# A change to a kernel

A Trainium2 kernel in raw Bass. Each change is traced through the code before it is run; then its result is given, and at the end why.

## The inputs

From the reference program:

~~~python
D_MODEL = 1024
BATCH = 1
SEQ = 1024
DEPTH = 1
CHUNK = 64
A_HEADS = 8
A_KV_HEADS = 2
A_HEAD_DIM = 64
A_GROUP = A_HEADS // A_KV_HEADS
A_WINDOW = 128
A_WIN_CHUNKS = A_WINDOW // CHUNK
A_KEYS = A_WIN_CHUNKS * CHUNK
B_HEADS = 4
B_HEAD_DIM = 128
CONV_WIDTH = 4
PEER_HEADS = 8
N_KEYS = 128
N_EXPERTS = N_KEYS * N_KEYS
PEER_QUERY_DIM = 256
PEER_TOPK = 16
PEER_TOKEN_BLOCK = 128
LN_EPS = 1e-5
NORM_EPS = 1e-6
DN_ALPHA = (2 * DEPTH) ** 0.25
DN_BETA = (8 * DEPTH) ** -0.25
A_Q_W = A_HEADS * A_HEAD_DIM
A_KV_W = A_KV_HEADS * A_HEAD_DIM
B_W = B_HEADS * B_HEAD_DIM
MIX_WIDTH = A_Q_W + B_W
IN_WIDTHS = (A_Q_W, A_KV_W, A_KV_W, 3 * B_W, B_W, B_HEADS, B_HEADS)
IN_PROJ_W = sum(IN_WIDTHS)
IN_SPLITS = tuple(int(s) for s in np.cumsum(IN_WIDTHS)[:-1])
kernel_name = 'hybrid_swa_gdn_peer_deepnorm'
_drawn_inputs = setup_inputs
def setup_inputs(seed: int = 0) -> dict:
    key = jax.random.key(seed)
    ks = jax.random.split(key, 20)
    f32 = jnp.float32
    L = DEPTH
    nrm = jax.random.normal
    x = nrm(ks[0], (BATCH, SEQ, D_MODEL), f32)
    ln_in_g = 1.0 + 0.02 * nrm(ks[1], (D_MODEL,), f32)
    ln_in_b = 0.02 * nrm(ks[2], (D_MODEL,), f32)
    col_scale = np.concatenate([np.ones(A_Q_W + A_KV_W), np.full(A_KV_W, DN_BETA),
                                np.ones(2 * B_W), np.full(B_W, DN_BETA),
                                np.ones(B_W + 2 * B_HEADS)]).astype(np.float32)
    w_in = nrm(ks[3], (L, D_MODEL, IN_PROJ_W), f32) * (D_MODEL ** -0.5) * jnp.asarray(col_scale)
    conv_w = nrm(ks[4], (L, CONV_WIDTH, 3 * B_W), f32) * (CONV_WIDTH ** -0.5)
    a_sinks = nrm(ks[5], (L, A_HEADS), f32)
    b_a_log = jnp.log(jax.random.uniform(ks[6], (L, B_HEADS), f32, minval=1.0, maxval=16.0))
    dt = jnp.exp(jax.random.uniform(ks[7], (L, B_HEADS), f32, minval=math.log(1e-3), maxval=math.log(1e-1)))
    b_dt_bias = dt + jnp.log(-jnp.expm1(-dt))
    b_norm_w = 1.0 + 0.02 * nrm(ks[8], (L, B_HEAD_DIM), f32)
    w_out = nrm(ks[9], (L, MIX_WIDTH, D_MODEL), f32) * (MIX_WIDTH ** -0.5) * DN_BETA
    ln1_g = 1.0 + 0.02 * nrm(ks[10], (L, D_MODEL), f32)
    ln1_b = 0.02 * nrm(ks[11], (L, D_MODEL), f32)
    w_query = nrm(ks[12], (L, D_MODEL, PEER_HEADS * PEER_QUERY_DIM), f32) * (D_MODEL ** -0.5)
    sub_keys = nrm(ks[13], (L, PEER_HEADS, 2, N_KEYS, PEER_QUERY_DIM // 2), f32) * ((PEER_QUERY_DIM // 2) ** -0.5)
    expert_u = nrm(ks[14], (L, N_EXPERTS, D_MODEL), f32) * (D_MODEL ** -0.5)
    expert_v = nrm(ks[15], (L, N_EXPERTS, D_MODEL), f32) * DN_BETA
    ln2_g = 1.0 + 0.02 * nrm(ks[16], (L, D_MODEL), f32)
    ln2_b = 0.02 * nrm(ks[17], (L, D_MODEL), f32)
    return {'x': x, 'ln_in_g': ln_in_g, 'ln_in_b': ln_in_b, 'w_in': w_in, 'conv_w': conv_w,
            'a_sinks': a_sinks, 'b_a_log': b_a_log, 'b_dt_bias': b_dt_bias, 'b_norm_w': b_norm_w,
            'w_out': w_out, 'ln1_g': ln1_g, 'ln1_b': ln1_b, 'w_query': w_query, 'sub_keys': sub_keys,
            'expert_u': expert_u, 'expert_v': expert_v, 'ln2_g': ln2_g, 'ln2_b': ln2_b}
def setup_inputs(seed=0):
    import zlib
    import numpy as np
    out = dict(_drawn_inputs(seed))
    spreads = {}
    factors = {'a_sinks': 4.608, 'b_norm_w': 3.216, 'ln2_g': 2.858, 'ln2_b': 2.874}
    for name, (base, spread) in spreads.items():
        noise = np.random.default_rng([zlib.crc32(name.encode()), seed]).standard_normal(out[name].shape)
        drawn = base * np.exp(spread * noise) if base else spread * noise
        out[name] = __import__('jax').numpy.asarray(drawn.astype(out[name].dtype))
    for name, factor in factors.items():
        out[name] = (out[name] * factor).astype(out[name].dtype)
    return out
~~~

## The kernel

This version passes the check below. Parts that the changes do not touch are left out, as marked.

~~~python
import concourse.bass as bass
from concourse import mybir
from collections import namedtuple
from contextlib import ExitStack
import numpy as np
P = 128
S = 1024
D = 1024
T = S // P
KD = D // P
CHUNK = 64
AH, AKV, AD = 8, 2, 64
BH, BD = 4, 128
TAPS = 4
PH, NK, TOPK = 8, 128, 16
SLOTS = PH * TOPK
NCQ = AH * AD // P
NCONV = 3 * BH
NZ = BH
IN_W = 2824
AV, CONV0, Z0 = NCQ, NCQ + 1, NCQ + 1 + NCONV
NPROJ = Z0 + NZ
# ... lines 23 to 28 left out
NV = 8
# ... lines 30 to 43 left out
    at = {n: half + half % 2 for n, half in vector.items() if n < 23}
# ... lines 45 to 51 left out
LATE_MIX = phase(list(range(7, 23)) + list(range(31, 37)),
                 [1, 2, 4, 5, 7, 8, 10, 11, 12, 13, 15, 15, 16, 17, 18, 20, 25, 26, 27, 28, 29, 30])
LATE_MIX_PE = tensor_phase(LATE_MIX, **route_phase(21, 2), n35=31)
NEXT_MIX = phase(list(range(23)) + list(range(31, 37)),
                 [31, 33, 34, 35, 36, 37, 38, 39, 40, 41, 43, 44, 45, 46, 47, 48, 49, 51, 51, 53, 55, 56, 57,
                  61, 61, 63, 63, 63, 63])
NEXT_MIX_PE = tensor_phase(NEXT_MIX, **route_phase(59, 2))
FIRST_TAIL = phase(range(37, 50), [33, 34, 38, 40, 42, 44, 46, 48, 50, 52, 54, 60, 61])
FIRST_TAIL_PE = {48: 60, 49: 62}
MIX = phase(list(range(23)) + list(range(31, 37)),
            [7, 9, 11, 13, 15, 17, 19, 21, 23, 25, 27, 29, 31, 33, 35, 36, 37, 39, 39, 41, 43, 45, 47,
             53, 55, 57, 59, 61, 63])
MIX_PE = tensor_phase(MIX, **route_phase(49, 1))
TAIL = phase(range(37, 50), [1, 3, 10, 14, 18, 20, 22, 26, 28, 30, 32, 50, 52])
TAIL_PE = {48: 51, 49: 54}
FOLD_SLOT, FOLDS = 1, 2
SUM_AT, ROWS_AT = 4, 6
# ... lines 69 to 81 stand in the diff
ALPHA = 2.0 ** 0.25
NEG = -1.0e30
FAR = 1.0e30
CONST_COLS = {}
_at = 0
for _name, _n in (("ident", P), ("upto", P), ("after", P), ("decay_mask", P), ("ones", 1), ("chunk_of", 2),
                  ("level", 6 * P), ("ident_a", P), ("dist", 192), ("iota50", 50), ("iota_first", NFIRST)):
    CONST_COLS[_name] = (_at, _at + _n)
    _at += _n
NCONST = _at
def pieces(table, half):
    halves = table if isinstance(table, dict) else dict(enumerate(table))
    return [n for n in sorted(halves) if halves[n] == half]
def units_beside(n):
    if n < 0:
        return range(NCHUNK, NCHUNK + AHEAD)
    first = NCHUNK + AHEAD + sum(BESIDE[:n])
    return range(first, first + BESIDE[n])
def constant_table():
    t = np.zeros((P, NCONST), np.float32)
    def put(name, a):
        lo, hi = CONST_COLS[name]
        t[:, lo:hi] = a.reshape(a.shape[0], -1)
    r = np.arange(P)
    same = (r[:, None] // CHUNK) == (r[None, :] // CHUNK)
# ... lines 107 to 111 left out
    put("chunk_of", np.stack([r // CHUNK == c for c in range(2)], 1).astype(np.float32))
# ... lines 113 to 130 left out
def build(nc, consts, x, ln_in_g, ln_in_b, w_in, conv_w, a_sinks, b_a_log, b_dt_bias, b_norm_w, w_out,
# ... lines 132 to 135 left out
    with ctx:
        def sb(name, shape, dt=fp32, c=ctx):
            return c.enter_context(nc.sbuf_tensor(name, shape, dt))
# ... lines 139 to 142 left out
        s_act = sem("s_act")
        s_pool = sem("s_pool")
        C = sb("C", [P, NCONST])
        def const(name):
            lo, hi = CONST_COLS[name]
            return C[:, lo:hi]
        ident = const("ident")
        banks = [ctx.enter_context(nc.psum_tensor(f"bank{i}", [P, 1024], fp32)) for i in range(4)]
        proj_dram = nc.dram_tensor("proj_dram", (P, NPROJ, S), fp32).ap()
        h_dram = nc.dram_tensor("h_dram", (T, P, D), fp32).ap()
        ak_dram = nc.dram_tensor("ak_dram", (P, CHUNK + S), fp32).ap()
        gates = sb("gates", [P, 2, T, BH])
        w_dram = nc.dram_tensor("w_dram", (P, 2 * PH * P), fp32).ap()
        wq = sb("wq", [P, KD, 2 * PH * P])
        s_wq = sem("s_wq")
        U = sb("U", [P, NU, D])
        V = sb("V", [P, NV, D])
        ZH = sb("ZH", [P, 32 * NSTEP + NSTEP - 1 + D])
        Zb, hx = ZH[:, 0:32 * NSTEP + NSTEP - 1], ZH[:, 32 * NSTEP + NSTEP - 1:]
        z_columns = ZH[:, NSTEP - 1:NSTEP - 1 + 32 * NSTEP].rearrange("p (b s j c) -> p b s j c", b=2, s=4, j=4)
        turned_keys = ZH[:, 0:2 * PH * NK].rearrange("p (i n) -> p i n", n=NK)
        raw_keys = U[:, 6:8, :].rearrange("p a (i n) -> p (a i) n", n=P)
        wbuf = U[:, 0:4, :].rearrange("p b (k n) -> p b k n", n=P)
        ybuf = U[:, 4, 0:768].rearrange("p (b n) -> p b n", b=2)
# ... lines 167 to 172 stand in the diff
        p_tap0 = [sem(f"p_tap0{u}") for u in range(2)]
        p_conv = [sem(f"p_conv{u}") for u in range(2)]
        p_stored = [sem(f"p_stored{u}") for u in range(2)]
        s_keys = sem("s_keys")
        s_keys_ps = sem("s_keys_ps")
        XB = 4
        s_small = sem("s_small")
        s_x_free = [sem(f"s_x_free{u}") for u in range(XB)]
        s_tr_free = [sem(f"s_tr_free{u}") for u in range(2)]
        a = ExitStack()
        scope[0] = a
        bc = sb("bc", [P, 2 * D], c=a)
        xin = sb("xin", [P, XB, D], c=a)
        nhalf = sb("nhalf", [P, 8], c=a)
        zpad = sb("zpad", [P, CHUNK], c=a)
        nl = sb("nl", [P, T * BH], c=a)[:, :]
        st = sb("st", [P, XB, 18], c=a)
        wab = sb("wab", [P, KD, 8], c=a)
# ... lines 191 to 200 left out
        s_hT_ps = [sem(f"s_hT_ps{u}") for u in range(2)]
        s_hT = sem("s_hT")
        s_cw_ps = sem("s_cw_ps")
        s_cw = sem("s_cw")
        s_ab_ps = sem("s_ab_ps")
        s_abT = sem("s_abT")
        s_ab_tok = sem("s_ab_tok")
        s_soft = sem("s_soft")
        s_soft2 = sem("s_soft2")
        s_pad = sem("s_pad")
        s_root_in = sem("s_root_in")
        s_root = sem("s_root")
        s_pad_out = sem("s_pad_out")
        NTAP = TAPS * NCONV
        w_in_v = w_in[0].rearrange("(k p) e -> p k e", p=P)
        x_v = x[0].rearrange("(t p) d -> t p d", p=P)
        unit_ps = [banks[3][:, 0:512], banks[3][:, 512:1024]]
# ... lines 218 to 238 stand in the diff
                last = nc.tensor.matmul(unit_ps[v % 2][:, 0:past + n], wbuf[:, load % 4, k, :], hT[:, k, lo - past:lo + n],
                                        start=k == 0, stop=k == KD - 1)
            last.then_inc(p_ps[v % 2], 1)
        def act_store(act, v):
            c, p = UNITS[v][1:]
            lo, n = PARTS[p]
            act.wait_ge(s_act, 1)
            act.sem_inc(s_act, -1)
            dst = ak_dram[:, CHUNK + lo:CHUNK + lo + n] if c == NCQ else proj_dram[:, c - (c > NCQ), lo:lo + n]
            act.dma_start(dst, obuf[:, v % 2, 0:n]).then_inc(p_stored[v % 2], 16)
        def act_first(act, v):
            load, c, p = UNITS[v]
            n, past = PARTS[p][1], before(v)
# ... lines 252 to 258 stand in the diff
                nc.scalar.activation(ybuf[:, u, 0:n], unit_ps[u][:, past:past + n], ACT.Copy,
                                     scale=cw[:, i:i + 1]).then_inc(p_tap0[u], 1)
                return
            act.wait_ge(p_stored[u], 16)
            act.sem_inc(p_stored[u], -16)
            if c < CONVS[0]:
                nc.scalar.copy(obuf[:, u, 0:n], unit_ps[u][:, 0:n]).then_inc(s_act, 1)
            else:
                nc.scalar.activation(ybuf[:, u, 0:n], unit_ps[u][:, 0:n], ACT.Silu).then_inc(s_act, 1)
                act.wait_ge(s_act, 1)
                act.sem_inc(s_act, -1)
                nc.scalar.activation(obuf[:, u, 0:n], ybuf[:, u, 0:n], ACT.Copy, scale=cw[:, NTAP:NTAP + 1]).then_inc(s_act, 1)
            act_store(act, v)
            act.sem_inc(p_psfree[u], 1)
        def act_second(act, v):
            c, p = UNITS[v][1:]
            u = v % 2
            if c not in CONVS:
# ... lines 277 to 279 left out
            act.wait_ge(p_stored[u], 16)
            act.sem_inc(p_stored[u], -16)
            nc.scalar.activation(obuf[:, u, 0:PARTS[p][1]], ybuf[:, u, 0:PARTS[p][1]], ACT.Silu).then_inc(s_act, 1)
            act_store(act, v)
        def dve_unit(dve, v):
            c, p = UNITS[v][1:]
            n, past = PARTS[p][1], before(v)
            u = v % 2
            if c not in CONVS:
                return
            dve.wait_ge(p_tap0[u], 1)
            dve.sem_inc(p_tap0[u], -1)
            for back in range(1, TAPS):
                i = c - CONVS[0] + (TAPS - 1 - back) * NCONV
                y = ybuf[:, u, 0:n] if past else ybuf[:, u, back:n]
                ps = unit_ps[u][:, past - back:past - back + n] if past else unit_ps[u][:, 0:n - back]
                nc.vector.scalar_tensor_tensor(y, ps, cw[:, i:i + 1], y, ALU.mult, ALU.add).then_inc(s_dve, 1)
                dve.wait_ge(s_dve, 1)
# ... lines 298 to 303 stand in the diff
                def load_rows(i):
                    u = i % XB
                    if i >= XB:
                        sp.wait_ge(s_x_free[u], 1)
                        sp.sem_inc(s_x_free[u], -1)
                        sp.wait_ge(s_h_out[u], 16)
                        sp.sem_inc(s_h_out[u], -16)
                    sp.dma_start(xin[:, u, :], x_v[i]).then_inc(s_x[u], 16)
                load_rows(0)
                sp.dma_start(bc[:, 0:D], ln_in_g.partition_broadcast(P)).then_inc(s_small, 16)
                sp.dma_start(bc[:, D:2 * D], ln_in_b.partition_broadcast(P)).then_inc(s_small, 16)
                load_rows(1)
                sp.dma_start(C[:, :], consts).then_inc(s_const, 16)
                load_rows(2)
                sp.dma_start(cwr[0:NTAP, :], conv_w[0].rearrange("t (c p) -> (t c) p", p=P)).then_inc(s_small, 16)
                sp.dma_start(cwr[NTAP:NTAP + 1, :], b_norm_w).then_inc(s_small, 16)
                sp.dma_start(hb[:, 0, :], b_dt_bias[0].partition_broadcast(P)).then_inc(s_small, 16)
# ... lines 321 to 343 left out
            def _(dve):
# ... lines 345 to 374 left out
                for i in range(T):
# ... lines 376 to 380 left out
                    if i == 0:
                        dve.wait_ge(s_cw, 1)
                        dve.sem_inc(s_cw, -1)
                        dve.sem_inc(p_psfree[0], 1)
                        dve.sem_inc(p_psfree[1], 1)
# ... lines 386 to 437 left out
                for v in range(NCHUNK):
                    dve_unit(dve, v)
            @block.tensor
            def _(pe):
# ... lines 442 to 444 left out
                nc.tensor.transpose(banks[3][:, 512:512 + NTAP + 1], cwr[:, :], ident[0:NTAP + 1, 0:NTAP + 1]).then_inc(s_cw_ps, 1)
                for i in range(T):
# ... lines 447 to 451 left out
                    for k in range(KD):
# ... lines 453 to 459 left out
                for half in range(2):
                    for k in range(KD):
                        last = nc.tensor.matmul(banks[2][0:8, 512 * half:512 * half + 512], wab[:, k, :],
                                                hT[:, k, 512 * half:512 * half + 512], start=k == 0, stop=k == KD - 1)
# ... lines 464 to 477 left out
                for v in range(T - 2, NCHUNK):
                    pe_unit(pe, v)
            @block.scalar
            def _(act):
                for u in range(2):
                    act.sem_inc(p_stored[u], 16)
# ... lines 484 to 487 left out
                nc.scalar.copy(cw, banks[3][:, 512:512 + NTAP + 1]).then_inc(s_cw, 1)
                def normalize(u):
                    act.wait_ge(s_stats[u], 1)
                    act.sem_inc(s_stats[u], -1)
                    nc.scalar.activation(xin[:, u, :], xin[:, u, :], ACT.Identity, bias=st[:, u, 15:16],
                                         scale=st[:, u, 14:15]).then_inc(s_norm[u], 1)
                def keep(i):
# ... lines 495 to 498 left out
                    nc.scalar.copy(hT[:, :, i * P:(i + 1) * P],
# ... lines 500 to 517 left out
                nc.scalar.copy(abT[:, :], banks[2][0:8, :]).then_inc(s_abT, 1)
# ... lines 519 to 521 left out
                nc.scalar.activation(gt[:, 2, :], gt[:, 2, :], ACT.Exp, scale=-1.0).then_inc(s_act, 1)
# ... lines 523 to 525 left out
                nc.scalar.activation(gt[:, 3, :], gt[:, 1, :], ACT.Copy, bias=1.0).then_inc(s_act, 1)
# ... lines 527 to 534 left out
                act.dma_start(ak_dram[:, 0:CHUNK], zpad[:, :]).then_inc(s_pad_out, 16)
                for half in range(2):
                    act.wait_ge(s_keys_ps, 1)
                    act.sem_inc(s_keys_ps, -1)
                    nc.scalar.copy(turned_keys[:, 8 * half:8 * half + 8, :].rearrange("p a n -> p (a n)"),
# ... lines 540 to 542 left out
                for v in range(T - 2, NCHUNK):
                    act_first(act, v)
                    act_second(act, v - 1)
                act_second(act, NCHUNK - 1)
                for u in range(2):
                    act.wait_ge(p_stored[u], 16)
# ... lines 549 to 570 left out
        yT = view(5632, KD, P)
        DT = view(6656, BH, P)
        on = view(6656, BH, P)
        MT, intraT = view(7168, BH, P), view(7680, BH, P)
        ytok = view(1024, AH * AD)
        h1T = view(0, KD, P)
# ... lines 577 to 584 left out
        def last_view(at, *dims, dt=fp32):
            return shaped(wq[:, KD - 1, at:at + int(np.prod(dims))], dims, dt)
# ... lines 587 to 594 left out
        akt = sb("akt", [P, CHUNK + P], c=b)
        vtok = sb("vtok", [P, 2, P], c=b)
        sml = sb("sml", [P, 64], c=b)
        att = sb("att", [P, 32], c=b)
        St = sb("St", [P, BH, P], c=b)
        pre = sb("pre", [P, D], c=b)
        pr = pre[:, :].rearrange("p (h n) -> p h n", n=256)
        sc = pr[:, :, CHUNK:CHUNK + 192]
        prT = pre[:, :].rearrange("p (i n) -> p i n", n=P)
        h1n = sb("h1n", [P, D], c=b)
        h1c = sb("h1c", [P, D], c=b)
        sink = sb("sink", [P, 2, AH], c=b)
        lnr = sb("lnr", [4 * KD, P], c=b)
        stb = sb("stb", [P, 16], c=b)
        eidx_n = sb("eidx_n", [P, SLOTS], u32, c=b)
        eidxT_n = sb("eidxT_n", [P, P], u32, c=b)
        egate_n = sb("egate_n", [P, SLOTS], c=b)
        egate = sb("egate", [P, SLOTS], c=b)
        eidx = sb("eidx", [P, 2, SLOTS], u32, c=b)
        eidxT = sb("eidxT", [P, 2, P], u32, c=b)
# ... lines 615 to 621 stand in the diff
        acc_ps = banks[3]
        heads = lambda a: a.rearrange("p (h n) -> p h n", h=BH)
        flat = lambda a: a.rearrange("p a n -> p (a n)")
        SS, RS, EG = sml[:, 0:8], sml[:, 8:16], sml[:, 16:32]
        CO = sml[:, 32:52].rearrange("p (c h) -> p c h", h=BH)
        NG4, SO = sml[:, 52:56], sml[:, 56:60]
        e_gc, e_rest, e_last = EG[:, 0:4], EG[:, 4:8], EG[:, 8:16]
        MX, SE, DEN, RD = att[:, 0:8], att[:, 8:16], att[:, 16:24], att[:, 24:32]
        b_raw = sem("b_raw")
        b_raw_free = sem("b_raw_free")
        b_load = sem("b_load")
        b_h1n_free = sem("b_h1n_free")
        b_wo_last = sem("b_wo_last")
        b_wo0 = sem("b_wo0")
        b_wo1 = sem("b_wo1")
        b_wo_free0 = sem("b_wo_free0")
        b_wo_free1 = sem("b_wo_free1")
# ... lines 639 to 700 left out
        b_projected = sem("b_projected")
# ... lines 702 to 705 left out
        w_xc = sem("w_xc")
# ... lines 707 to 711 left out
        g_vfree = [sem(f"g_vfree{k}") for k in range(NV // 4)]
# ... lines 713 to 740 left out
        def bc3(a, n=P):
            return a.unsqueeze(2).to_broadcast([a.shape[0], a.shape[1], n])
# ... lines 743 to 757 left out
        with nc.Block() as block:
            @block.sync
            def _(sp):
                sp.dma_start(lnr[0 * KD:1 * KD, :], ln1_g.rearrange("o (c n) -> (o c) n", n=P)).then_inc(b_load, 16)
                sp.dma_start(lnr[1 * KD:2 * KD, :], ln1_b.rearrange("o (c n) -> (o c) n", n=P)).then_inc(b_load, 16)
                sp.dma_start(lnr[2 * KD:3 * KD, :], ln2_g.rearrange("o (c n) -> (o c) n", n=P)).then_inc(b_load, 16)
                sp.dma_start(lnr[3 * KD:4 * KD, :], ln2_b.rearrange("o (c n) -> (o c) n", n=P)).then_inc(b_load, 16)
                sp.dma_start(sink[:, 0, :], a_sinks[0].partition_broadcast(P)).then_inc(b_load, 16)
                wo_v = w_out[0].rearrange("(k p) d -> k p d", p=P)
                def loads(t):
                    sp.wait_ge(b_raw_free, 1)
                    sp.sem_inc(b_raw_free, -1)
                    sp.dma_start(raw[:, :, :], proj_dram[:, :, bass.ts(t, P)]).then_inc(b_raw, 16)
                    sp.dma_start(akt[:, :], ak_dram[:, bass.ds(t * P, CHUNK + P)]).then_inc(b_raw, 16)
                def more_loads(t):
# ... lines 773 to 775 left out
                    for k in range(KD - 2):
                        if k == 4 and streamed(t):
                            sp.wait_ge(w_stored, 16)
                            sp.wait_ge(w_free, 1)
                            sp.sem_inc(w_free, -1)
                            sp.dma_start(w_part, w_dram[:, :]).then_inc(w_in, 16)
                        sp.wait_ge(b_wo_free1 if k % 2 else b_wo_free0, 1)
                        sp.sem_inc(b_wo_free1 if k % 2 else b_wo_free0, -1)
                        sp.dma_start(wo[k % 2], wo_v[k]).then_inc((b_wo1 if k % 2 else b_wo0), 16)
                    sp.wait_ge(b_h1n_free, 1)
                    sp.sem_inc(b_h1n_free, -1)
                    sp.dma_start(h1n[:, :], wo_v[KD - 1]).then_inc(b_wo_last, 16)
                    sp.wait_ge(b_wo_free0, 1)
                    sp.sem_inc(b_wo_free0, -1)
                    sp.dma_start(wo[0], wo_v[KD - 2]).then_inc(b_wo0, 16)
                def store(t):
                    sp.wait_ge(t_out, 1)
                    sp.sem_inc(t_out, -1)
                    sp.dma_start(out[0, bass.ts(t, P), :], pre[:, :]).then_inc(t_stored, 16)
# ... lines 795 to 801 stand in the diff
                    more_loads(t)
                with sp.Fori(0, T - 4) as t:
                    loads(t + 4)
                    store(t)
                    sp.sem_inc(b_pr_free, 1)
                    more_loads(t + 4)
                for t in range(T - 4, T - 1):
                    store(t)
                    sp.sem_inc(t_free, 1)
                store(T - 1)
            @block.gpsimd
            def _(pool):
                def u_row(e, c):
                    if c % 2 == 0:
                        pool.wait_ge(g_ufree[c // 2 % (NU // 2)], 1)
                        pool.sem_inc(g_ufree[c // 2 % (NU // 2)], -1)
                    pool.indirect_dma_start(U[:, c % NU, :], None, expert_u[0],
                                            rows(ap=eidx[:, e, c:c + 1], axis=0)).then_inc(g_u[c % NU], 16)
                def v_row(e, c):
                    if c % 4 == 0:
                        pool.wait_ge(g_vfree[c // 4 % 2], 1)
                        pool.sem_inc(g_vfree[c // 4 % 2], -1)
                    token = c % 4 * NSTEP + c // 4
                    pool.indirect_dma_start(V[:, c % NV, :], None, expert_v[0],
                                            rows(ap=eidxT[:, e, token:token + 1], axis=0)).then_inc(g_v[c % NV // 2], 16)
                def v_wide(e, c):
# ... lines 828 to 830 left out
                    if ring < 2:
                        if c % 4 == 0:
                            pool.wait_ge(g_vfree[ring], 1)
                            pool.sem_inc(g_vfree[ring], -1)
                        pool.indirect_dma_start(V[:, c % 16, :], None, expert_v[0], index).then_inc(g_v[c % 16 // 2], 16)
# ... lines 836 to 879 left out
            def _(pe):
# ... lines 881 to 900 left out
                def scores(hh):
                    lo = 64 * hh
                    for i in range(4):
                        last = nc.tensor.matmul(b0[:, 256 * i:256 * i + 192], raw[lo:lo + 64, i, :], akt[lo:lo + 64, :],
# ... lines 905 to 920 left out
                def chunk_values(c):
                    lo = 64 * c
                    for h in range(BH):
                        last = nc.tensor.matmul(g[2][lo:lo + 64, h * P:(h + 1) * P], wk[:, BH + h, lo:lo + 64], St[:, h, :],
                                                start=True, stop=True)
                    last.then_inc(b_vps, 1)
                def chunk_output(c):
                    lo = 64 * c
                    pe.wait_ge(b_vnew, 1)
                    pe.sem_inc(b_vnew, -1)
                    for h in range(BH):
                        o = g[3][lo:lo + 64, h * P:(h + 1) * P]
                        nc.tensor.matmul(o, qk_ch[:, 4 + h, lo:lo + 64], St[:, h, :], start=True, stop=False, skip_group_check=True)
                        nc.tensor.matmul(o, intraT[lo:lo + 64, h, lo:lo + 64], vnew[lo:lo + 64, h, :],
                                         start=False, stop=True, skip_group_check=True)
                    for h in range(BH):
                        last = nc.tensor.matmul(g[0][:, h * P:(h + 1) * P], kdec[lo:lo + 64, h, :], vnew[lo:lo + 64, h, :],
                                                start=True, stop=True)
                    last.then_inc(b_o_ds, 1)
                def out_slice(k, n):
                    w = h1n if k == KD - 1 else wo[k % 2]
                    return nc.tensor.matmul(b0[:, 512 * n:512 * n + 512], yT[:, k, :], w[:, 512 * n:512 * n + 512],
                                            start=k == 0, stop=k == KD - 2)
                def project_out(ks):
                    for k in ks:
# ... lines 946 to 949 left out
                        if k < KD - 3:
                            last.then_inc((b_wo_free1 if k % 2 else b_wo_free0), 1)
                def norm_rows(r, s_ready):
                    for i in range(2):
                        for c in range(KD):
                            j = (r + i) * KD + c
                            last = nc.tensor.matmul(banks[1 + i][:, c * P:(c + 1) * P],
                                                    ident[0:4 * KD, j:j + 1].to_broadcast([4 * KD, P]),
                                                    lnr[:, :], start=True, stop=True)
                    last.then_inc(s_ready, 1)
                def queries(q):
                    for i in range(2 * q, 2 * q + 2):
                        o = banks[1 + i // 8][:, (i % 8) * P:(i % 8 + 1) * P]
                        for k in range(KD):
                            last = nc.tensor.matmul(o, wq[:, k, i * P:(i + 1) * P], h1T[:, k, :], start=k == 0, stop=k == KD - 1)
# ... lines 965 to 971 left out
                def route(i, from_dram):
# ... lines 973 to 977 left out
                    for k in range(4 * half, 4 * half + 4):
                        w = w_part if from_dram and k == KD - 1 else wq[:, k, :]
                        last = nc.tensor.matmul(o, h1T[:, k, :], w[:, 512 * group:512 * group + 512], start=k == 0, stop=k == KD - 1)
                    if i in (3, 7):
                        last.then_inc(b_scores, 1)
                def piece(n, t, folded=True):
# ... lines 984 to 992 left out
                        nc.tensor.matmul(g[3][:, 4:8], const("after"), gate, start=True, stop=True)
# ... lines 994 to 1018 left out
                        nc.tensor.matmul(g[2], const("after"), bI, start=True, stop=True).then_inc(b_kk, 1)
# ... lines 1020 to 1071 left out
                    elif n == 18:
# ... lines 1073 to 1077 left out
                        for n in range(2):
                            out_slice(KD - 1, n)
                    elif n == 19:
                        pe.wait_ge(b_wo0, 16)
                        pe.sem_inc(b_wo0, -16)
                        for n in range(2):
                            last = out_slice(KD - 2, n)
# ... lines 1085 to 1089 left out
                    elif n == 22:
                        pe.wait_ge(b_h1, 1)
                        pe.sem_inc(b_h1, -1)
                        for k in range(KD):
# ... lines 1094 to 1121 left out
                def turn_query(u):
                    hp, half = u // 2, u % 2
                    for i in range(4):
                        last = nc.tensor.transpose(acc_ps[:, i * P:(i + 1) * P], wq[:, 4 * half + i, hp * P:(hp + 1) * P], ident)
                    last.then_inc(w_x, 1)
                def fold(u):
                    pe.wait_ge(w_xc, 1)
                    pe.sem_inc(w_xc, -1)
# ... lines 1130 to 1133 left out
                    for i in range(4):
                        last = nc.tensor.matmul(acc_ps[:, 512 + i * P:512 + (i + 1) * P], turned_query[:, u % 2, i, :],
# ... lines 1136 to 1141 left out
                def seed():
# ... lines 1143 to 1145 left out
                    for n in range(2):
                        last = nc.tensor.matmul(acc_ps[:, 512 * n:512 * n + 512], const("ident_a"), h1c[:, 512 * n:512 * n + 512],
                                                start=True, stop=False, skip_group_check=True)
                    last.then_inc(g_seed, 1)
                def weighted(t, i, wide=False):
# ... lines 1151 to 1154 left out
                    buf = [(U[:, 4 * (i % 2) + j, :] if in_u else V[:, 4 * (i % 2) + j, :]) for j in range(4)]
                    for c in range(4 * i, 4 * i + 4, 1 if in_u else 2):
                        pe.wait_ge(g_u[c % NU] if in_u else g_v[c % NV // 2], wide_arrived(t, c) if wide else v_arrived(t, c))
                    for n in range(2):
                        for j in range(4):
                            at = NSTEP * (16 * (i // 4 % 2) + 4 * (i % 4) + j) + NSTEP - 1
                            last = nc.tensor.matmul(acc_ps[NSTEP * j:NSTEP * j + NSTEP, 512 * n:512 * n + 512],
# ... lines 1162 to 1168 left out
                    if i == NSTEP - 1:
# ... lines 1170 to 1172 left out
                        pe.sem_inc(g_ufree[2 * (i % 2) + 1] if in_u else g_vfree[i % 2], 1)
# ... lines 1174 to 1177 left out
                    else:
                        last.then_inc(g_vfree[i % 2], 1)
# ... lines 1180 to 1202 left out
                    pe_unit(pe, v)
                for n in range(NPIECE):
                    piece(n, 0, False)
                    for v in units_beside(n):
                        pe_unit(pe, v)
                    if n == 20:
                        pe.wait_ge(s_wq, 64)
                        pe.sem_inc(s_wq, -64)
                pe.wait_ge(p_psfree[0], 1)
                pe.wait_ge(p_psfree[1], 1)
                turn_query(0)
                for s in range(USEG):
                    at(TENSOR_AT, 2 * s, 1)
                    at(TENSOR_AT, 2 * s + 1, 1)
                    if FOLD_SLOT <= s < FOLD_SLOT + 4 * PH // FOLDS:
                        for u in range(FOLDS * (s - FOLD_SLOT), FOLDS * (s - FOLD_SLOT) + FOLDS):
                            fold(u)
# ... lines 1220 to 1228 stand in the diff
                    for half in (2 * (USEG + s), 2 * (USEG + s) + 1):
                        at(TENSOR_AT, half, 1)
                        at(EARLY_MIX_PE, half, 2)
                for s in range(USEG):
                    for half in (2 * s, 2 * s + 1):
                        at(LATE_MIX_PE, half, 2)
                        at(FIRST_TAIL_PE, half, 2)
                        at(NEXT_MIX_PE, half, 3)
                    if s % 2:
                        weighted(0, NSTEP // 2 + s // 2)
                with pe.Fori(0, T - 4) as t:
                    segment(t + 2, 2)
                segment(T - 2, 1)
                segment(T - 1, 0)
                seed()
                norm_rows(2, t_ln)
                for i in range(NSTEP):
# ... lines 1246 to 1250 left out
            def _(act):
                def probs(hh):
                    act.wait_ge(b_sc_s, 1)
                    act.sem_inc(b_sc_s, -1)
                    for i in range(4):
                        h = 4 * hh + i
                        nc.scalar.activation(pr[:, i, CHUNK:CHUNK + 192], sc[:, i, :], ACT.Exp, bias=MX[:, h:h + 1],
                                             scale=float(AD) ** -0.5, accum_out=DEN[:, h:h + 1]).then_inc(s_act, 1)
# ... lines 1259 to 1265 left out
                def turned():
                    act.wait_ge(b_prT_ps, 1)
                    act.sem_inc(b_prT_ps, -1)
                    nc.scalar.copy(flat(prT), b0[:, :]).then_inc(b_prT_done, 1)
                def level():
                    act.wait_ge(b_lvP, 1)
                    act.sem_inc(b_lvP, -1)
                    nc.scalar.copy(flat(Pm), g[0]).then_inc(b_lvPs, 1)
                def piece(n, t, folded=True):
                    if n == 0:
# ... lines 1276 to 1279 left out
                        nc.scalar.copy(vtok[:, 0, :], g[3][:, 128:256]).then_inc(s_act, 1)
# ... lines 1281 to 1288 left out
                    elif n == 2:
                        act.wait_ge(b_tokT, 1)
                        act.sem_inc(b_tokT, -1)
                        nc.scalar.copy(flat(qk_ch[:, 0:8, :]), banks[1][:, :]).then_inc(s_act, 1)
                        nc.scalar.copy(flat(qk_ch[:, 8:12, :]), g[2]).then_inc(s_act, 1)
# ... lines 1294 to 1308 left out
                    elif n == 10:
# ... lines 1310 to 1313 left out
                        nc.scalar.copy(flat(wk), banks[1][:, :]).then_inc(b_wk_done, 1)
                        act.wait_ge(b_yaT_ps, 1)
                        act.sem_inc(b_yaT_ps, -1)
                        nc.scalar.copy(flat(yT[:, 0:4, :]), b0[:, 512:1024]).then_inc(b_yT_a, 1)
# ... lines 1318 to 1329 left out
                    elif n == 21:
                        act.wait_ge(b_norm_in, 1)
                        act.sem_inc(b_norm_in, -1)
                        nc.scalar.activation(pre[:, :], pre[:, :], ACT.Identity, bias=stb[:, 15:16], scale=stb[:, 14:15]).then_inc(b_normed, 1)
                    elif n == 22:
                        act.wait_ge(b_h1T_ps, 1)
                        act.sem_inc(b_h1T_ps, -1)
                        nc.scalar.copy(flat(h1T), b0[:, :]).then_inc(b_h1T, 1)
                    elif n == 26 and not folded:
                        act.wait_ge(b_q_ps, 1)
                        act.sem_inc(b_q_ps, -1)
                        nc.scalar.copy(flat(qT[:, 0:8, :]), banks[1][:, :]).then_inc(b_qT, 1)
                    elif n == 30 and not folded:
                        act.wait_ge(b_q_ps, 1)
                        act.sem_inc(b_q_ps, -1)
                        nc.scalar.copy(flat(qT[:, 8:16, :]), banks[2][:, :]).then_inc(b_qT, 1)
                    elif n == 39:
                        act.wait_ge(b_soft, 1)
                        act.sem_inc(b_soft, -1)
                        best = lists_for(t).best
                        nc.scalar.activation(best, best, ACT.Exp).then_inc(b_exped, 1)
# ... lines 1351 to 1357 stand in the diff
                    nc.scalar.copy(hx, h1n[:, :]).then_inc(b_hx, 1)
                    act.wait_ge(b_hx, 1)
                    act.sem_inc(b_h1n_free, 1)
                def fold_out(u):
                    hp, half = u // 2, u % 2
                    act.wait_ge(w_y, 1)
                    act.sem_inc(w_y, -1)
                    nc.scalar.copy(wq[:, 4 * half:4 * half + 4, hp * P:(hp + 1) * P],
                                   acc_ps[:, 512:1024].rearrange("p (k n) -> p k n", n=P)).then_inc(w_yfree, 1)
                columns = actT[:, :].rearrange("p (j q s) -> p q s j", j=4, s=4)
                def fill(q):
                    act.wait_ge(g_zfree, 1)
                    act.sem_inc(g_zfree, -1)
                    nc.scalar.copy(z_columns[:, q % 2, :, :, 0], columns[:, q, :, :]).then_inc(g_zb[q % 2], 1)
                def drain():
                    act.wait_ge(g_accps, 1)
                    act.sem_inc(g_accps, -1)
                    nc.scalar.copy(pre[:, :], acc_ps[:, :]).then_inc(s_act, 1)
# ... lines 1376 to 1379 left out
                def weights(behind=True):
# ... lines 1381 to 1383 left out
                    nc.scalar.activation(gl[:, :], dots[:, 0, :], ACT.Gelu).then_inc(g_gelu, 1)
# ... lines 1385 to 1388 left out
                    nc.scalar.copy(actT[:, :], b0[:, 0:P]).then_inc(s_act, 1)
# ... lines 1390 to 1397 left out
                def norm():
                    act.wait_ge(t_norm_in, 1)
                    act.sem_inc(t_norm_in, -1)
                    nc.scalar.activation(pre[:, :], pre[:, :], ACT.Identity, bias=st2[:, 15:16], scale=st2[:, 14:15]).then_inc(t_normed, 1)
# ... lines 1402 to 1414 left out
                            if ahead > 0:
                                at(TAIL, half, t + 1)
                            if ahead > 1:
                                at(MIX_PE, half, t + 2)
                        if 4 <= s <= 24 and s % 4 == 0:
                            fill(1 + s // 4)
                act.sem_inc(g_zfree, 2)
                for v in units_beside(-1):
                    act_first(act, v)
                for n in range(NPIECE):
                    piece(n, 0, False)
                    for v in units_beside(n - 1):
                        act_second(act, v)
                    for v in units_beside(n):
                        act_first(act, v)
                    if n == 47:
                        for u in range(2):
# ... lines 1432 to 1439 stand in the diff
                    if FOLD_SLOT <= s < FOLD_SLOT + 4 * PH // FOLDS:
                        for u in range(FOLDS * (s - FOLD_SLOT), FOLDS * (s - FOLD_SLOT) + FOLDS):
                            fold_in(u)
                            if u > 0:
                                fold_out(u - 1)
                    elif s == FOLD_SLOT + 4 * PH // FOLDS:
                        fold_out(4 * PH - 1)
# ... lines 1447 to 1452 stand in the diff
                for s in range(VSEG):
                    if s in (4, 8, 12):
                        fill(1 + s // 4)
                    for half in (2 * (USEG + s), 2 * (USEG + s) + 1):
                        at(SCALAR_AT, half, 1)
                        at(EARLY_MIX_ACT, half, 2)
                for s in range(USEG):
                    for half in (2 * s, 2 * s + 1):
                        at(LATE_MIX_PE, half, 2)
                        if LATE_MIX_PE[22] == half:
                            rows_ahead()
                        at(FIRST_TAIL, half, 2)
                        at(NEXT_MIX_PE, half, 3)
                    if s in (1, 9, 17):
                        fill(5 + s // 8)
                with act.Fori(0, T - 4) as t:
                    segment(t + 2, 2)
# ... lines 1470 to 1486 left out
            def _(dve):
                def soften(hh, t):
# ... lines 1489 to 1495 left out
                    if isinstance(t, int) and t == 0:
                        nc.vector.memset(sc[:, :, 0:CHUNK], NEG).then_inc(s_dve, 1)
# ... lines 1498 to 1513 left out
                def pad():
                    nc.vector.memset(pr[:, :, 0:CHUNK], 0.0).then_inc(s_dve, 1)
# ... lines 1516 to 1555 left out
                def new_values(c):
                    lo = 64 * c
                    dve.wait_ge(b_vps, 1)
                    dve.sem_inc(b_vps, -1)
                    nc.vector.tensor_tensor(vnew[lo:lo + 64, :, :], wk[lo:lo + 64, 0:BH, :], heads(g[2])[lo:lo + 64],
# ... lines 1561 to 1600 left out
                def piece(n, t):
# ... lines 1602 to 1624 left out
                    elif n == 2:
# ... lines 1626 to 1642 left out
                        for dst, src, i in ((qk_tok[:, 0:4, :], g[0], 0), (qk_tok[:, 4:8, :], g[0], 1), (qk_tok[:, 8:12, :], g[1], 2),
                                            (kdec, g[1], 3), (kbe, g[1], 4)):
                            nc.vector.tensor_tensor(dst, heads(src), bc3(CO[:, i, :]), ALU.mult).then_inc(s_dve, 1)
# ... lines 1646 to 1777 left out
                    elif n == 37:
# ... lines 1779 to 1785 left out
                        for dst, src, table in ((cand, tv, PAIR_ROWS), (cid, ftop, PAIR_ROWS), (first, ftop, FIRST_ROWS)):
                            for i0, i1, w, at in table:
                                o = dst[:, :, at:at + (i1 - i0) * w].rearrange("p h (i j) -> p h i j", j=w)
                                nc.vector.tensor_tensor(o, src[:, :, 0, i0:i1].unsqueeze(3).to_broadcast([P, PH, i1 - i0, w]),
                                                        src[:, :, 1, 0:w].unsqueeze(2).to_broadcast([P, PH, i1 - i0, w]),
# ... lines 1791 to 1862 left out
                def dot(t, c, rows=h1c[:, :]):
                    dve.wait_ge(g_u[c % NU], u_arrived(t, c))
                    ins = nc.vector.tensor_tensor_reduce(out=U[:, c % NU, :], in0=U[:, c % NU, :], in1=rows, scale=1.0,
                                                         scalar=0.0, op0=ALU.mult, op1=ALU.add, accum_out=dots[:, 0, c:c + 1])
# ... lines 1867 to 1870 left out
                def dot_halves(t, c, rows):
                    dve.wait_ge(g_u[c % NU], u_arrived(t, c))
                    for half in range(2):
                        lo = D // 2 * half
                        ins = nc.vector.tensor_tensor_reduce(out=U[:, c % NU, lo:lo + D // 2], in0=U[:, c % NU, lo:lo + D // 2],
                                                             in1=rows[:, lo:lo + D // 2], scale=1.0, scalar=0.0, op0=ALU.mult,
                                                             op1=ALU.add, accum_out=dots[:, half, c:c + 1])
                    if c == SLOTS - 1:
# ... lines 1879 to 1881 left out
                        nc.vector.tensor_tensor(dots[:, 0, :], dots[:, 0, :], dots[:, 1, :], ALU.add).then_inc(g_dots, 1)
# ... lines 1883 to 1888 left out
                def next_rows(src, s_free):
                    nc.vector.tensor_copy(h1c[:, :], src).then_inc(s_dve, 1)
# ... lines 1891 to 1995 left out
def kernel(**inputs):
# ... lines 1997 to 2004 left out
    for name in _INS:
        a = _np.ascontiguousarray(inputs[name])
        arrays[f"in_{name}"] = a
        args.append(nc.dram_tensor(f"in_{name}", a.shape, _mybir.dt.from_np(a.dtype), kind="ExternalInput").ap())
# ... lines 2009 to 2012 left out
~~~

## The check

Each version is built for the chip and then run in the instruction-level simulator with its race detector on. The run must end, and the outputs must be finite and agree with the reference within bounds. A version can fail by a data race, a semaphore race, a deadlock, NaN or inf, wrong values, a read of memory that it has not written, or a refusal by the build. The simulator fills memory that was never written with NaN and refuses most reads of bytes that still belong to an earlier tile. The race detector takes semaphore waits and drains, with what follows from them, as order. Queue order serves between TensorE's matmuls and transposes, except in the row-tile case below; on another engine it does not order a compute instruction's write after an earlier compute instruction's read, whatever the distance. It also counts as data races, when nothing orders them, two engines on one PSUM bank and 32-partition quadrant, reads included; two matmuls from different row tiles of one tiling mode into one bank and quadrant; and two Pool instructions in which different Q7 cores both read or both write the same 16 partitions, the cores being counted from each operand's start partition. A wait on an engine's compute instruction covers its earlier compute instructions. Most reads of SBUF or PSUM bytes last written under another tensor's name are refused, padding included.

## Change 1, to the kernel above

~~~diff
--- before.py
+++ after.py
@@ -69,13 +69,17 @@
 CONVS = range(6, 18)
 NCHUNK = 22
 PARTS = [(0, 256), (256, 384), (640, 384)]
-LATER = list(CONVS) + [c for c in range(NCHUNK) if c not in CONVS]
-LOADS = list(range(NCHUNK)) + LATER
-UNITS = [(c, c, 0) for c in range(NCHUNK)] + [(NCHUNK + i, c, p) for i, c in enumerate(LATER) for p in (1, 2)]
+PLAIN = [c for c in range(NCHUNK) if c not in CONVS]
+LOADS = list(range(NCHUNK)) + list(CONVS) + PLAIN
+UNITS = ([(c, c, 0) for c in range(NCHUNK)] + [(NCHUNK + i, c, p) for i, c in enumerate(CONVS) for p in (1, 2)]
+         + [(NCHUNK + len(CONVS) + i, c, 1) for i, c in enumerate(PLAIN)])
+LATE_SLOT = 18
 AHEAD = 2
 BESIDE = [1] * 23 + [0] * 8 + [1] * 11 + [0] * 8
 for _n in (1, 2, 10, 13, 14, 15, 20, 21):
     BESIDE[_n] += 1
+for _n in (3, 4, 5, 6, 7, 8, 9, 11, 12, 16):
+    BESIDE[_n] -= 1
 ARENA = 8192
 LN_EPS = 1e-5
 NORM_EPS = 1e-6
@@ -167,6 +171,8 @@
         obuf = U[:, 5, 0:768].rearrange("p (b n) -> p b n", b=2)
         cw = U[:, 4, 768:768 + TAPS * NCONV + 1]
         hT = V
+        late_wbuf = V[:, :, 0:384].rearrange("p k (b n) -> p b k n", n=P)
+        late_obuf = [V[:, 3 * u:3 * u + 3, 384:512] for u in range(2)]
         p_w = [sem(f"p_w{u}") for u in range(4)]
         p_ps = [sem(f"p_ps{u}") for u in range(2)]
         p_psfree = [sem(f"p_psfree{u}") for u in range(2)]
@@ -218,21 +224,20 @@
         def before(v):
             c, p = UNITS[v][1:]
             return TAPS - 1 if c in CONVS and p else 0
-        def columns_of(load):
-            c = LOADS[load]
+        def columns_of(c):
             if c < NCQ:
                 return [(64 * half, w_in_v[:, :, 64 * c + 256 * half:64 * c + 256 * half + 64]) for half in range(2)]
             return [(0, w_in_v[:, :, P * c:P * c + P])]
         def load_weights(act, load):
-            for at, src in columns_of(load):
+            for at, src in columns_of(LOADS[load]):
                 act.dma_start(wbuf[:, load % 4, :, at:at + src.shape[2]], src).then_inc(p_w[load % 4], 16)
         def pe_unit(pe, v):
             load, c, p = UNITS[v]
             lo, n = PARTS[p]
             past = before(v)
             if p < 2:
-                pe.wait_ge(p_w[load % 4], 16 * len(columns_of(load)))
-                pe.sem_inc(p_w[load % 4], -16 * len(columns_of(load)))
+                pe.wait_ge(p_w[load % 4], 16 * len(columns_of(c)))
+                pe.sem_inc(p_w[load % 4], -16 * len(columns_of(c)))
             pe.wait_ge(p_psfree[v % 2], 1)
             pe.sem_inc(p_psfree[v % 2], -1)
             for k in range(KD):
@@ -252,7 +257,7 @@
             u = v % 2
             act.wait_ge(p_ps[u], 1)
             act.sem_inc(p_ps[u], -1)
-            if p != 1 and load + 4 < len(LOADS):
+            if (p != 1 or c not in CONVS) and load + 4 < len(LOADS):
                 load_weights(act, load + 4)
             if c in CONVS:
                 i = c - CONVS[0] + (TAPS - 1) * NCONV
@@ -298,6 +303,43 @@
                 dve.sem_inc(s_dve, -1)
             dve.sem_inc(p_conv[u], 1)
             dve.sem_inc(p_psfree[u], 1)
+        def late_weights(act, i):
+            for at, src in columns_of(PLAIN[i]):
+                act.dma_start(late_wbuf[:, i % 3, :, at:at + src.shape[2]], src).then_inc(p_w[i % 3], 16)
+        def late_pe(pe, i):
+            c, u = PLAIN[i], i % 2
+            lo, n = PARTS[2]
+            pe.wait_ge(p_w[i % 3], 16 * len(columns_of(c)))
+            pe.sem_inc(p_w[i % 3], -16 * len(columns_of(c)))
+            pe.wait_ge(p_psfree[u], 1)
+            pe.sem_inc(p_psfree[u], -1)
+            for k in range(KD):
+                last = nc.tensor.matmul(unit_ps[u][:, 0:n], late_wbuf[:, i % 3, k, :], hT[:, k, lo:lo + n],
+                                        start=k == 0, stop=k == KD - 1)
+            last.then_inc(p_ps[u], 1)
+        def late_act(act, i, norm_w):
+            c, u = PLAIN[i], i % 2
+            lo, n = PARTS[2]
+            ps = unit_ps[u][:, 0:n].rearrange("p (k n) -> p k n", n=P)
+            act.wait_ge(p_ps[u], 1)
+            act.sem_inc(p_ps[u], -1)
+            if i + 3 < len(PLAIN):
+                late_weights(act, i + 3)
+            if i >= 2:
+                act.wait_ge(p_stored[u], 16)
+                act.sem_inc(p_stored[u], -16)
+            if c < CONVS[0]:
+                nc.scalar.copy(late_obuf[u], ps).then_inc(s_act, 1)
+            else:
+                nc.scalar.activation(late_obuf[u], ps, ACT.Silu).then_inc(s_act, 1)
+                act.wait_ge(s_act, 1)
+                act.sem_inc(s_act, -1)
+                nc.scalar.activation(late_obuf[u], late_obuf[u], ACT.Copy, scale=norm_w).then_inc(s_act, 1)
+            act.wait_ge(s_act, 1)
+            act.sem_inc(s_act, -1)
+            act.sem_inc(p_psfree[u], 1)
+            dst = ak_dram[:, CHUNK + lo:CHUNK + lo + n] if c == NCQ else proj_dram[:, c - (c > NCQ), lo:lo + n]
+            act.dma_start(dst.rearrange("p (k n) -> p k n", n=P), late_obuf[u]).then_inc(p_stored[u], 16)
         with nc.Block() as block:
             @block.sync
             def _(sp):
@@ -615,7 +657,8 @@
         dots = sb("dots", [P, 2, SLOTS], c=b)
         actT = sb("actT", [P, P], c=b)
         gl = actT
-        turned_query = V[:, 4, :].rearrange("p (b k n) -> p b k n", b=2, n=P)
+        turned_query = V[:, :, 512:640].rearrange("p (b k) n -> p b k n", b=2)
+        norm_w = dots[:, 1, 0:1]
         st2 = stb
         b0 = banks[0]
         g = [banks[1][:, 0:512], banks[1][:, 512:1024], banks[2][:, 0:512], banks[2][:, 512:1024]]
@@ -795,7 +838,7 @@
                     sp.wait_ge(t_stored, 16)
                     sp.sem_inc(t_stored, -16)
                 for t in range(4):
-                    if t == 2:
+                    if t >= 2:
                         sp.wait_ge(b_projected, 1)
                         sp.sem_inc(b_projected, -1)
                     loads(t)
@@ -1220,9 +1263,11 @@
                     elif s == FOLD_SLOT + 4 * PH // FOLDS:
                         pe.wait_ge(w_yfree, 1)
                         pe.sem_inc(w_yfree, -1)
-                        pe.sem_inc(g_vfree[0], 1)
-                        pe.sem_inc(g_vfree[1], 1)
                         pe.sem_inc(s_folded, 2)
+                    if LATE_SLOT <= s < LATE_SLOT + len(PLAIN):
+                        late_pe(pe, s - LATE_SLOT)
+                pe.wait_ge(p_psfree[0], 1)
+                pe.wait_ge(p_psfree[1], 1)
                 seed()
                 for s in range(VSEG):
                     weighted(0, s, True)
@@ -1351,7 +1396,7 @@
                 def fold_in(u):
                     act.wait_ge(w_x, 1)
                     act.sem_inc(w_x, -1)
-                    nc.scalar.copy(turned_query[:, u % 2, :, :].rearrange("p k n -> p (k n)"), acc_ps[:, 0:512]).then_inc(w_xc, 1)
+                    nc.scalar.copy(turned_query[:, u % 2, :, :], acc_ps[:, 0:512].rearrange("p (k n) -> p k n", n=P)).then_inc(w_xc, 1)
                 def keep():
                     act.dma_start(w_dram[:, :], wq[:, KD - 1, :]).then_inc(w_stored, 16)
                 def rows_ahead():
@@ -1432,8 +1477,13 @@
                             act.wait_ge(p_stored[u], 16)
                             act.sem_inc(p_stored[u], -16)
                         act.sem_inc(b_projected, 1)
+                        nc.scalar.copy(norm_w, cw[:, NTAP:NTAP + 1]).then_inc(s_act, 1)
+                        act.wait_ge(s_act, 1)
+                        act.sem_inc(s_act, -1)
                         for k in range(NU // 2):
                             act.sem_inc(g_ufree[k], 1)
+                        for i in range(3):
+                            late_weights(act, i)
                 for s in range(USEG):
                     at(SCALAR_AT, 2 * s, 1)
                     at(SCALAR_AT, 2 * s + 1, 1)
@@ -1447,6 +1497,14 @@
                         act.wait_ge(s_folded, 1)
                         act.sem_inc(s_folded, -1)
                         keep()
+                    if LATE_SLOT <= s < LATE_SLOT + len(PLAIN):
+                        late_act(act, s - LATE_SLOT, norm_w)
+                    elif s == LATE_SLOT + len(PLAIN):
+                        for u in range(2):
+                            act.wait_ge(p_stored[u], 16)
+                            act.sem_inc(p_stored[u], -16)
+                            act.sem_inc(g_vfree[u], 1)
+                        act.sem_inc(b_projected, 1)
                 act.wait_ge(g_zero, 1)
                 act.sem_inc(g_zero, -1)
                 weights(False)
~~~

### Trace

1. Hunks in order.
   - Tables: PLAIN, new LOADS and UNITS, LATE_SLOT = 18, ten BESIDE entries reduced.
   - `late_wbuf` = V[:, :, 0:384] and `late_obuf` = V[:, 0:3 or 3:6, 384:512].
   - `columns_of` takes a column block; the load trigger also fires for plain units with p = 1.
   - New `late_weights`, `late_pe`, `late_act`: p_w[0..2], p_ps, p_psfree, p_stored, s_act, bank halves of banks[3].
   - `turned_query` moves to V[:, :, 512:640]; `norm_w` = dots[:, 1, 0:1].
   - sync waits b_projected at t = 2 and t = 3.
   - PE: g_vfree increments removed, late_pe for s = 18..27, then p_psfree waits before `seed()`.
   - ACT: fold_in reshaped, norm_w copy, three late loads, late_act, then at s = 28 p_stored waits, g_vfree and b_projected increments.

2. Counts. PLAIN = 0..5 and 18..21, ten blocks. LOADS = 22+12+10 = 44. UNITS = 22+24+10 = 56. BESIDE summed to 23+11+8 = 42, and 22+2+42 = 66 = the old 22+44. It is now 32, and 24+32 = 56. The entries lowered (3..9, 11, 12, 16) were all 1 and become 0, none negative. All units remain covered.

3. Weight ring in the early part. Do loads and waits pair? A p = 0 unit triggers load+4. A conv p = 1 does not and its p = 2 does. A plain p = 1 now does, through `c not in CONVS`. PE waits for p < 2, once per load. Conv p = 2 reuses the buffer, which is not refilled until its p_ps arrives. Load 43 is the last. `len(columns_of(c))` equals the old value, since c = LOADS[load]. This pairs.

4. Act order with zero entries. act_second for slot n-1's units precedes act_first for slot n, and no slot has more than two units, so ybuf[u] is never taken before its act_second. An empty range changes nothing. The DVE's own unit loop in this block is left out; it presumably iterates the same ranges.

5. Is V free where it is reused? hT = V holds 1024 columns. Late units read `hT[:, k, 640:1024]` only. Parts 0 and 1 read columns up to 639, conv part 2 reads from 637. late_wbuf (0:384), late_obuf (384:512) and turned_query (512:640) do not touch 640 onward. late_weights is issued at n = 47, after ACT consumed p_ps of every unit, the last being beside piece 41. PE's reads are therefore complete, and turned_query is written later still. All carry the name V, so no name conflict arises. The two 3x128 halves of late_obuf use rows 0..2 and 3..5, disjoint.

6. Semaphore values for late units.
   - p_w: all 44 loads are consumed, so zero at n = 47. Loads 0, 1, 2 go to p_w[0..2]. Blocks 0..3 use two DMAs, 32, matching the wait; later ones 16. Load i+3 is issued after p_ps for i, so its buffer has been read and its semaphore decremented.
   - p_psfree: PE waits for 1 on each before `turn_query(0)` without subtracting, leaving 1 and 1. late_pe(0), late_pe(1) consume these; late_pe(2) needs late_act(0). After five units per half the last ACT increment leaves 1, which the final PE waits take before `seed()`.
   - p_stored: zero after n = 47. For u = 0, stores at i = 0,2,4,6,8 give five increments; waits at i = 2,4,6,8 and at s = 28 give five. The same holds for u = 1.

7. banks[3] hand-over. Folds run at s = 1..16 (4*8/2 = 16 slots). At s = 17 PE takes w_yfree, which `fold_out(31)` raises after its copy from acc_ps[:,512:]. The fold_in reads of acc_ps[:,0:512] are covered by w_xc. late_pe(0) writes at s = 18. ACT reading one half while PE writes the other is two banks, since each half is 2 KiB. The pieces printed use banks 0..2. Closed.

8. Operands. late_wbuf[:, b, k, :] is 128 columns by 128 partitions, and the moving operand is 384 wide, under 512 fp32. ACT may write SBUF from PSUM with a [P,3,128] pattern. The DRAM rearrangement splits 384 into 3x128. The in-place Silu then scale has an s_act wait between. The PSUM release follows an s_act wait.

9. norm_w. cw lies in U row 4, released by g_ufree. The copy to dots[:,1,0:1] completes by its s_act wait before those increments, and before any late_act. Can anything overwrite it before blocks 18..21 (s = 24..27)? `dot` writes only dots[:,0,c]; `dot_halves` writes dots[:,1,c], and would destroy it at c = 0. The caller that chooses between them for block 0 is left out. `dot` has default rows h1c, and the first `seed()` reads h1c for block 0, so h1c holds block 0's rows, which fits plain `dot`. It remains a risk, not a finding.

10. DRAM readers. loads(0), loads(1) read columns below 256, part 0. loads(2), loads(3) read 256..511 and loads(4) reads 512..639, all part 1 and stored before the first b_projected. loads(5) needs 640 onward; sync took the second b_projected before loads(3). The ak shift by CHUNK asks for earlier columns only. No DRAM race follows.

11. Can the second b_projected wait block? It stands after more_loads(2), so block 2's inputs are already issued; loads(3) serves block 3, whose pieces start in NEXT_MIX, after the V segments. ACT reaches s = 28 without needing block 2 or 3 data, as EARLY_MIX begins in the V segments. No cycle.

12. Is b_projected a semaphore race? ACT's second increment is not visibly ordered after sync's first wait; the count may be 2 there. Both increments come from one engine in program order, so the first wait is always met by the first increment at least, and the second, after one subtraction, needs the second. Different producers cannot swap. The result is the same either way, though a strict reading that every increment must be ordered with every wait would object. This leaves real doubt.

13. g_vfree moves from s = 17 on PE to s = 28 on ACT. Data: late_obuf stores have landed by p_stored, late_wbuf reads have ended by p_ps, and hT reads likewise; turned_query reads ended before w_y. Gathers into V are thus ordered. Could Pool stall? If its left-out order put a V gather ahead of U gathers needed before s = 28, the chain would lock. U has NU rows as a ring, so U gathers run only a few slots ahead; block 0's V rows naturally follow all 128 U rows, which is late enough. PE's later increments follow Pool's consumption.

14. Cross-engine order in slots 18..27: PE issues its pieces, then late_pe; ACT issues its pieces, then late_act. ACT's p_ps wait has its producer earlier in PE's same slot, and PE's p_psfree wait refers to ACT two slots back. No cycle.

15. Weighing. The riskiest new access is the late reuse of V below the live columns 640..1023, closed by the p_ps waits and, towards Pool, by the p_stored waits before `act.sem_inc(g_vfree[u], 1)`. Residual doubts are the unordered second b_projected increment, the hidden Pool order, and norm_w under dot_halves. None is certain on the printed lines, so a pass is forecast.

Verdict before the run: it passes the check (chance of passing: 66 in 100).

### Result

The version failed with a data race.

~~~text
RaceCondition: Single-core race (core 0)
WRITE(V) without proper synchronization with prior op READ(V) that updates p_stored1 to 16, but this WRITE only waited on p_stored1 >= 0 since its last clear or decrement (528 increments before that are not counted). Both are SDMA packets (numbered per (queue, engine) ring, over the whole run, in the order their producers registered them): prior is packets on HWDGE queue of Activation (qActDynamicHW) engines 0,1,2,3,4,5,6,7,8,9,10,11,12,13,14,15 (#141 on engine 0); current is packets on SWDGE queue 0 (qPoolDynamic) engines 0,1,2,3,4,5,6,7,8,9,10,11,12,13,14,15 (#131 on engine 0): different DMA [cut]
Prior Instruction I-11220 : ACT DMACopy out=[dt.float32@proj_dram_set+21120:[[21504, 128], [128, 3], [1, 128]]] in=[dt.float32@V_set+3456:[[8192, 128], [1024, 3], [1, 128]]] queue=qActDynamicHW mode=Copy oob_is_err=True cce_op=AluOpType.bypass single_packet=False ant_dge_precooked=True  update:S[p_stored1]+=16
Current Instruction I-2120 :  PL DMACopy out=[dt.float32@V_set+3072:[[8192, 128], [1, 1024]]] in=[dt.float32@in_expert_v_set:[[1024, 16384], [1, 1024]], dt.uint32@eidxT_set+96:[[256, 128], [1, 1]], R[Pool_last_index_2118]] queue=qPoolDynamic mode=Copy oob_is_err=True cce_op=AluOpType.bypass single_packet=False ant_dge_precooked=False  update:S[g_v1]+=16
~~~

## Trying a fix

The message sets a gather on the Pool queue against an Activation store that reads V from element 3456 = 3 * 1024 + 384, which is `late_obuf[1]`. Its target offset 21120 = 20 * 1024 + 640 is block 21, so this is `late_act` with i = 9. The gather writes V from 3072, row 3, with index column 96 = 3 * 32: c = 3, freed by `g_vfree[0]`. But `late_obuf[1]` spans rows 3 to 5, across both row groups. The added `act.sem_inc(g_vfree[u], 1)` stands inside the loop, so group 0 is released after the wait on `p_stored[0]` alone. A repair must put both store waits before either release. Moving the two increments behind the loop does so and keeps the buffers. The printed release of `g_ufree` at n = 47 already follows both waits.

~~~diff
--- before.py
+++ after.py
@@ -1504,5 +1504,6 @@
                             act.wait_ge(p_stored[u], 16)
                             act.sem_inc(p_stored[u], -16)
-                            act.sem_inc(g_vfree[u], 1)
+                        act.sem_inc(g_vfree[0], 1)
+                        act.sem_inc(g_vfree[1], 1)
                         act.sem_inc(b_projected, 1)
                 act.wait_ge(g_zero, 1)
~~~

Both last stores are waited for before Pool may write any row of V, and the earlier stores were waited for in `late_act`. Each semaphore keeps its number of increments, and the added wait for group 0 is on a store already issued, so no cycle arises. The second `b_projected` increment follows the first on the same engine, which is safe. What remains is a later fault that this one hid, such as a use of `dots` or V in left-out lines. Chance of passing: 87 in 100.

The patched version passed the check.

The run confirms the cause: with both increments behind the loop the race is gone and no second fault shows; the patched version was not run on a chip. The patch cures the fault and keeps the buffers and the late units. It gives up only the chance for Pool to refill V rows 0 to 2 while the u = 1 store is still outstanding; row 3 was never free then. The text before the run said that a repair must put both store waits before either release, which is too strict. With the buffers as they are, both groups need the wait on `p_stored[1]`, and group 1 needs only that one. By the code printed, placing `late_obuf[u]` in rows 4 * u to 4 * u + 2 would also keep each store within the group that its own wait precedes; that version was not run.

## Why change 1 failed

What decides is the Trainium skill's DMA page: a DMA's completion semaphore says that it has finished, so each release must come behind completion waits that cover every store that reads the rows it opens. Before the change no store of a projection unit read V, since `obuf` lay in U, and both `p_stored` waits preceded the `g_ufree` increments.

On a chip the same window exists: expert rows could replace part of block 21's gate values before they reach `proj_dram`. How often that would happen is not run.

The trace in hindsight. Step 13 went wrong. It said that stores "have landed by p_stored" and that "Gathers into V are thus ordered", treating the two waits as one event before both increments. The loop body interleaves them: wait 0, free ring 0, wait 1, free ring 1. Step 5 had already set down rows "0..2 and 3..5", but checked them only against each other and not against Pool's rings of four. Writing rows 0 to 3 beside `g_vfree[0]` and rows 3 to 5 beside `p_stored[1]` shows the overlap.

Step 15 repeats the error by naming that very loop as the closing line.

Step 12's doubt about `b_projected`, step 9's about `norm_w` and step 13's about a Pool stall did not materialise: the patched version keeps the lines of the first two, still releases V at s = 28, and passes. For `b_projected`, the second increment is ordered after the first on one engine, and that is enough. The counts in steps 2 and 6 stand on recount.

To carry over. When a buffer is laid over a ring that another engine refills, list for each release semaphore the rows it opens and the completion wait for every user of those rows. A loop that waits and releases per index is safe only if every row that a release opens is covered by waits already passed; here the staging buffers took three rows each and the rings four.
